# Attention softmax pipeline: building of the diagonal reciprocal matrices moved from GpSimd to ScalarE, and VectorE's per-unit steps reordered

A Trainium2 kernel in raw Bass, reviewed for correctness before it was run.

## The reference

~~~python
import functools
import jax, jax.numpy as jnp
from jax import lax
import numpy as np
D_MODEL = 1024
BATCH = 1
SEQ = 512
DEPTH = 2
DEC_BATCH = 1
DEC_SEQ = 64
PAST_LEN = 256
CHUNK = 64
Q_BLOCK = 128
N_HEADS = 8
Q_LORA = 256
KV_LORA = 128
NOPE_DIM = 64
ROPE_DIM = 32
V_DIM = 64
QK_DIM = NOPE_DIM + ROPE_DIM
ATTN_W = N_HEADS * V_DIM
POOL_W = D_MODEL - ATTN_W
POOL_WINDOWS = (2, 4, 8, 16)
POOL_GROUPS = len(POOL_WINDOWS)
POOL_GC = POOL_W // POOL_GROUPS
POOL_HIST = max(POOL_WINDOWS) - 1
IN_W = Q_LORA + KV_LORA + ROPE_DIM + POOL_W
MIX_W = ATTN_W + POOL_W
D_FF = 128 * ((8 * D_MODEL // 3 + 127) // 128)
N_EXPERTS = 8
TOP_K = 2
D_EXPERT = D_FF // 2
N_DENSE = (DEPTH + 1) // 2
N_MOE = DEPTH // 2
ROPE_THETA = 10000.0
EPS = 1e-6
ATTN_SCALE = QK_DIM ** -0.5
NEG_INF = -1e30
kernel_name = 'hymba_mla_pool_stream_step'
def rms_norm(x, g):
    xf = x.astype(jnp.float32)
    y = xf * lax.rsqrt(jnp.mean(xf * xf, axis=-1, keepdims=True) + EPS)
    return (y * g.astype(jnp.float32)).astype(x.dtype)
def rope_tables(pos0, T):
    pos = jnp.arange(T, dtype=jnp.float32) + pos0
    inv = 1.0 / (ROPE_THETA ** (jnp.arange(0, ROPE_DIM, 2, dtype=jnp.float32) / ROPE_DIM))
    ang = pos[:, None] * inv[None, :]
    return jnp.cos(ang), jnp.sin(ang)
def apply_rope(x, cos, sin):
    extra = x.ndim - 3
    shp = (1, cos.shape[0]) + (1,) * extra + (cos.shape[1],)
    c = cos.reshape(shp)
    s = sin.reshape(shp)
    xf = x.astype(jnp.float32)
    half = ROPE_DIM // 2
    x1, x2 = xf[..., :half], xf[..., half:]
    return jnp.concatenate([x1 * c - x2 * s, x1 * s + x2 * c], axis=-1).astype(x.dtype)
def mla_queries(q_lat, p, cos, sin):
    B, T = q_lat.shape[:2]
    q = (rms_norm(q_lat, p['g_q_lat']) @ p['w_uq']).reshape(B, T, N_HEADS, QK_DIM)
    qn = rms_norm(q[..., :NOPE_DIM], p['g_qn_nope'])
    qr = apply_rope(rms_norm(q[..., NOPE_DIM:], p['g_qn_rope']), cos, sin)
    return qn, qr
def mla_cache_rows(kv_lat, kr_raw, p, cos, sin):
    ckv = rms_norm(kv_lat, p['g_kv_lat'])
    kr = apply_rope(rms_norm(kr_raw, p['g_kn_rope']), cos, sin)
    return ckv, kr
def mla_expand(ckv, p):
    B, S = ckv.shape[:2]
    kv = (ckv @ p['w_ukv']).reshape(B, S, N_HEADS, NOPE_DIM + V_DIM)
    kn = rms_norm(kv[..., :NOPE_DIM], p['g_kn_nope'])
    v = kv[..., NOPE_DIM:]
    return kn, v
def attend(qn, qr, kn, kr, v, mask):
    s = (jnp.einsum('bqhd,bkhd->bhqk', qn, kn).astype(jnp.float32)
         + jnp.einsum('bqhr,bkr->bhqk', qr, kr).astype(jnp.float32)) * ATTN_SCALE
    if mask is not None:
        s = jnp.where(mask[None, None], s, NEG_INF)
    prob = jax.nn.softmax(s, axis=-1).astype(v.dtype)
    return jnp.einsum('bhqk,bkhd->bqhd', prob, v)
def prompt_attention(qn, qr, kn, kr, v):
    B, T = qn.shape[:2]
    nb = T // Q_BLOCK
    qn_b = qn.reshape(B, nb, Q_BLOCK, N_HEADS, NOPE_DIM).transpose(1, 0, 2, 3, 4)
    qr_b = qr.reshape(B, nb, Q_BLOCK, N_HEADS, ROPE_DIM).transpose(1, 0, 2, 3, 4)
    key_chunk = jnp.arange(T) // CHUNK
    def block(args):
        qn_i, qr_i, i = args
        q_chunk = (i * Q_BLOCK + jnp.arange(Q_BLOCK)) // CHUNK
        mask = key_chunk[None, :] <= q_chunk[:, None]
        return attend(qn_i, qr_i, kn, kr, v, mask)
    out = lax.map(block, (qn_b, qr_b, jnp.arange(nb)))
    return out.transpose(1, 0, 2, 3, 4).reshape(B, T, ATTN_W)
def pool_mix(u, hist, pos0, w_pool, pool_scale):
    B, T = u.shape[:2]
    ext = jnp.concatenate([hist, u], axis=1)
    ef = ext.astype(jnp.float32)
    cs = jnp.concatenate([jnp.zeros((B, 1, POOL_W), jnp.float32), jnp.cumsum(ef, axis=1)], axis=1)
    pos = jnp.arange(T, dtype=jnp.float32) + pos0
    end = cs[:, POOL_HIST + 1:]
    parts = []
    for g, w in enumerate(POOL_WINDOWS):
        sl = slice(g * POOL_GC, (g + 1) * POOL_GC)
        start = POOL_HIST + 1 - w
        wsum = end[..., sl] - cs[:, start:start + T, sl]
        cnt = jnp.minimum(pos + 1.0, float(w))[None, :, None]
        parts.append(wsum / cnt - ef[:, POOL_HIST:, sl])
    d = jnp.concatenate(parts, axis=-1).astype(u.dtype).reshape(B, T, POOL_GROUPS, POOL_GC)
    y = jnp.einsum('btgc,gcd->btgd', d, w_pool).reshape(B, T, POOL_W) * pool_scale
    return y, ext[:, -POOL_HIST:]
def token_mixer(h, pos0, ckv_past, kr_past, pool_hist, p):
    B, T = h.shape[:2]
    z = h @ p['w_in']
    o1 = Q_LORA
    o2 = o1 + KV_LORA
    o3 = o2 + ROPE_DIM
    q_lat, kv_lat, kr_raw, u = z[..., :o1], z[..., o1:o2], z[..., o2:o3], z[..., o3:]
    cos, sin = rope_tables(pos0, T)
    qn, qr = mla_queries(q_lat, p, cos, sin)
    ckv_new, kr_new = mla_cache_rows(kv_lat, kr_raw, p, cos, sin)
    if ckv_past is None:
        kn, v = mla_expand(ckv_new, p)
        attn = prompt_attention(qn, qr, kn, kr_new, v)
        pool_hist = jnp.zeros((B, POOL_HIST, POOL_W), u.dtype)
    else:
        ckv_all = jnp.concatenate([ckv_past, ckv_new], axis=1)
        kr_all = jnp.concatenate([kr_past, kr_new], axis=1)
        kn, v = mla_expand(ckv_all, p)
        attn = attend(qn, qr, kn, kr_all, v, None).reshape(B, T, ATTN_W)
    pool_out, pool_new = pool_mix(u, pool_hist, pos0, p['w_pool'], p['pool_scale'])
    y = jnp.concatenate([attn, pool_out], axis=-1) @ p['w_out']
    return y, ckv_new, kr_new, pool_new
def swiglu(h, wg, wu, wd):
    return (jax.nn.silu(h @ wg) * (h @ wu)) @ wd
def moe_swiglu(h, w_router, b_router, wg, wu, wd):
    logits = (h @ w_router).astype(jnp.float32) + b_router.astype(jnp.float32)
    top_v, top_i = lax.top_k(logits, TOP_K)
    top_w = jax.nn.softmax(top_v, axis=-1)
    comb = jnp.sum(jax.nn.one_hot(top_i, N_EXPERTS, dtype=jnp.float32) * top_w[..., None],
                   axis=-2).astype(h.dtype)
    out = jnp.zeros_like(h)
    for e in range(N_EXPERTS):
        out = out + comb[..., e:e + 1] * swiglu(h, wg[e], wu[e], wd[e])
    return out
def trunk_layer(x, c, pos0, ckv_past, kr_past, pool_hist, p, ffn):
    mod = jax.nn.silu(c) @ p['w_ada'] + p['b_ada']
    sh1, sc1, g1, sh2, sc2, g2 = [m[:, None, :] for m in jnp.split(mod, 6, axis=-1)]
    h = rms_norm(x, p['g_mix']) * (1.0 + sc1) + sh1
    y, ckv_new, kr_new, pool_new = token_mixer(h, pos0, ckv_past, kr_past, pool_hist, p)
    x = x + g1 * y
    h = rms_norm(x, p['g_ffn']) * (1.0 + sc2) + sh2
    x = x + g2 * ffn(h)
    return x, ckv_new, kr_new, pool_new
def setup_inputs(seed: int = 0) -> dict:
    key = jax.random.key(seed)
    ks = jax.random.split(key, 31)
    f32 = jnp.float32
    D = D_MODEL
    def nrm(k, shape, scale=1.0):
        return jax.random.normal(k, shape, f32) * scale
    def gain(k, shape):
        return 1.0 + 0.05 * jax.random.normal(k, shape, f32)
    return {
        'x_prompt': nrm(ks[0], (BATCH, SEQ, D)),
        'x_sample': nrm(ks[1], (DEC_BATCH, DEC_SEQ, D)),
        'c_prompt': nrm(ks[2], (BATCH, D)),
        'c_sample': nrm(ks[3], (DEC_BATCH, D)),
        'cache_ckv': nrm(ks[4], (DEPTH, DEC_BATCH, PAST_LEN, KV_LORA)),
        'cache_krope': nrm(ks[5], (DEPTH, DEC_BATCH, PAST_LEN, ROPE_DIM)),
        'state_pool': nrm(ks[6], (DEPTH, DEC_BATCH, POOL_HIST, POOL_W)),
        'g_mix': gain(ks[7], (DEPTH, D)),
        'g_ffn': gain(ks[8], (DEPTH, D)),
        'w_ada': nrm(ks[9], (DEPTH, D, 6 * D), D ** -0.5),
        'b_ada': nrm(ks[10], (DEPTH, 6 * D), 0.02),
        'w_in': nrm(ks[11], (DEPTH, D, IN_W), D ** -0.5),
        'g_q_lat': gain(ks[12], (DEPTH, Q_LORA)),
        'g_kv_lat': gain(ks[13], (DEPTH, KV_LORA)),
        'w_uq': nrm(ks[14], (DEPTH, Q_LORA, N_HEADS * QK_DIM), Q_LORA ** -0.5),
        'w_ukv': nrm(ks[15], (DEPTH, KV_LORA, N_HEADS * (NOPE_DIM + V_DIM)), KV_LORA ** -0.5),
        'g_qn_nope': gain(ks[16], (DEPTH, NOPE_DIM)),
        'g_qn_rope': gain(ks[17], (DEPTH, ROPE_DIM)),
        'g_kn_nope': gain(ks[18], (DEPTH, NOPE_DIM)),
        'g_kn_rope': gain(ks[19], (DEPTH, ROPE_DIM)),
        'w_pool': nrm(ks[20], (DEPTH, POOL_GROUPS, POOL_GC, POOL_GC), POOL_GC ** -0.5),
        'pool_scale': gain(ks[21], (DEPTH, POOL_W)),
        'w_out': nrm(ks[22], (DEPTH, MIX_W, D), MIX_W ** -0.5),
        'w_ffn_gate': nrm(ks[23], (N_DENSE, D, D_FF), D ** -0.5),
        'w_ffn_up': nrm(ks[24], (N_DENSE, D, D_FF), D ** -0.5),
        'w_ffn_down': nrm(ks[25], (N_DENSE, D_FF, D), D_FF ** -0.5),
        'w_router': nrm(ks[26], (N_MOE, D, N_EXPERTS), D ** -0.5),
        'b_router': nrm(ks[27], (N_MOE, N_EXPERTS), 0.01),
        'w_exp_gate': nrm(ks[28], (N_MOE, N_EXPERTS, D, D_EXPERT), D ** -0.5),
        'w_exp_up': nrm(ks[29], (N_MOE, N_EXPERTS, D, D_EXPERT), D ** -0.5),
        'w_exp_down': nrm(ks[30], (N_MOE, N_EXPERTS, D_EXPERT, D), D_EXPERT ** -0.5),
    }
def reference(x_prompt, x_sample, c_prompt, c_sample, cache_ckv, cache_krope, state_pool,
              g_mix, g_ffn, w_ada, b_ada, w_in, g_q_lat, g_kv_lat, w_uq, w_ukv,
              g_qn_nope, g_qn_rope, g_kn_nope, g_kn_rope, w_pool, pool_scale, w_out,
              w_ffn_gate, w_ffn_up, w_ffn_down, w_router, b_router,
              w_exp_gate, w_exp_up, w_exp_down):
    xp, xs = x_prompt, x_sample
    ckv_p, kr_p, pool_p = [], [], []
    ckv_s, kr_s, pool_s = [], [], []
    for l in range(DEPTH):
        p = {
            'g_mix': g_mix[l], 'g_ffn': g_ffn[l], 'w_ada': w_ada[l], 'b_ada': b_ada[l],
            'w_in': w_in[l], 'g_q_lat': g_q_lat[l], 'g_kv_lat': g_kv_lat[l],
            'w_uq': w_uq[l], 'w_ukv': w_ukv[l],
            'g_qn_nope': g_qn_nope[l], 'g_qn_rope': g_qn_rope[l],
            'g_kn_nope': g_kn_nope[l], 'g_kn_rope': g_kn_rope[l],
            'w_pool': w_pool[l], 'pool_scale': pool_scale[l], 'w_out': w_out[l],
        }
        j = l // 2
        if l % 2 == 0:
            ffn = functools.partial(swiglu, wg=w_ffn_gate[j], wu=w_ffn_up[j], wd=w_ffn_down[j])
        else:
            ffn = functools.partial(moe_swiglu, w_router=w_router[j], b_router=b_router[j],
                                    wg=w_exp_gate[j], wu=w_exp_up[j], wd=w_exp_down[j])
        xp, a, b, cc = trunk_layer(xp, c_prompt, 0, None, None, None, p, ffn)
        xs, d, e, f = trunk_layer(xs, c_sample, PAST_LEN, cache_ckv[l], cache_krope[l],
                                  state_pool[l], p, ffn)
        ckv_p.append(a)
        kr_p.append(b)
        pool_p.append(cc)
        ckv_s.append(d)
        kr_s.append(e)
        pool_s.append(f)
    return (xp, xs,
            jnp.stack(ckv_p), jnp.stack(kr_p), jnp.stack(pool_p),
            jnp.stack(ckv_s), jnp.stack(kr_s), jnp.stack(pool_s))
_drawn_inputs = setup_inputs
def setup_inputs(seed=0):
    import zlib
    import numpy as np
    out = dict(_drawn_inputs(seed))
    spreads = {}
    factors = {'g_qn_rope': 8.0, 'b_router': 6.15, 'g_qn_nope': 2.926, 'g_kn_nope': 5.362}
    for name, (base, spread) in spreads.items():
        noise = np.random.default_rng([zlib.crc32(name.encode()), seed]).standard_normal(out[name].shape)
        drawn = base * np.exp(spread * noise) if base else spread * noise
        out[name] = __import__('jax').numpy.asarray(drawn.astype(out[name].dtype))
    for name, factor in factors.items():
        out[name] = (out[name] * factor).astype(out[name].dtype)
    return out
~~~

## The kernel before

This version deadlocked:

~~~text
DeadlockException: Deadlock detected!
simulate(): machine quiescent with 21 timeline(s) still parked — deadlock:
  core 0 I-12721: parked on SemWait { wait: SyncWait { sync_type: semaphore, id: 161, ant_name: Some("max_done"), wait_mode: sem_ge_imm, wait_value: Some(4), wait_reg: None }, receive_overhead_ns: 4 }
  core 0 I-1533: parked on DeviceAcquire { device: Engine { engine: PE, component: WAIT_STAGE }, role: OTHER, parts: DeviceParts { mask: 65535, mode: 0 } }
  core 0 I-1533: parked on SemWait { wait: SyncWait { sync_type: semaphore, id: 164, ant_name: Some("diag_done"), wait_mode: sem_ge_imm, wait_value: Some(1), wait_reg: None }, receive_overhead_ns: 29 }
  core 0 I-1535: parked on DeviceAcquire { device: Engine { engine: PE, component: WAIT_STAGE }, role: OTHER, parts: DeviceParts { mask: 65535, mode: 0 } }
  core 0 I-15547: parked on SemWait { wait: SyncWait { sync_type: semaphore, id: 165, ant_name: Some("pT_done"), wait_mode: sem_ge_imm, wait_value: Some(1), wait_reg: None }, receive_overhead_ns: 7 }
  core 0 I-15549: parked on DeviceAcquire { device: Engine { engine: DVE, component: WAIT_STAGE }, role: OTHER, parts: DeviceParts { mask: 65535, mode: 0 } }
  core 0 I-15551: parked on DeviceAcquire { device: Engine { engine: DVE, component: WAIT_STAGE }, role: OTHER, parts: DeviceParts { mask: 65535, mode: 0 } }
  core 0 I-15553: parked on DeviceAcquire { device: Engine { engine: DVE, component: WAIT_STAGE }, role: OTHER, parts: DeviceParts { mask: 65535, mode: 0 } }
[cut]
~~~

Parts that the change does not touch are left out, as marked.

~~~python
from contextlib import ExitStack
import concourse.bass as bass
from concourse import mybir
ALU = mybir.AluOpType
ACT = mybir.ActivationFunctionType
F32 = mybir.dt.float32
U32 = mybir.dt.uint32
F32R = mybir.dt.float32r
AX = mybir.AxisListType
P = 128
D = 1024
KD = D // P
T_P, T_S = 512, 64
T = T_P + T_S
HALF = T // 2
DEPTH = 2
PAST = 256
CHUNK = 64
NH = 8
Q_LORA, KV_LORA = 256, 128
NOPE, ROPE, VD = 64, 32, 64
QK = NOPE + ROPE
LAT = Q_LORA + KV_LORA + ROPE
POOL_G = 4
HIST = 15
N_EXP = 8
F_EXP = 1408
KF = F_EXP // P
W_GU = (512, 512, 384)
W_DN = 512
GRP_T = 3
GRP = GRP_T * P
MAX_OVER = 2
N_LIST = N_EXP + MAX_OVER + 1
MOE_SLOTS = 6
MOE_SLOT = 2048
V_END = 2 * 3 * MOE_SLOT
N_TURNS = (KF + 1) // 2
DENSE_UNITS = 2 * KF + 2 * KD
NORM_T = 96
NORM_N = T // NORM_T
N_DENSE_PARTS = 2
EPS = 1e-6
SCALE = QK ** -0.5
NEG = -1e30
TILES = [(t * P, min(P, T - t * P)) for t in range((T + P - 1) // P)]
KEYS = T_P + PAST + T_S
KTILES = [(t * P, min(P, KEYS - t * P)) for t in range((KEYS + P - 1) // P)]
NT, NKT = len(TILES), len(KTILES)
EXT = HIST + T_P + HIST + T_S
S_AT = HIST + T_P
SLOTS = 5
SLOT = 2 * KF * P
ADA_W = 256
ADA_PARTS = KD // 2
ADA_JOBS = 6 * DEPTH
EXP_N = KF + KD // 2
UNITS = [(i, h) for i in range(NT) for h in range(NH)]
MASKS = T_P // P
QKM = QK + MASKS
S_BUF, P_BUF, T_BUF = 3, 3, 2
EXPERT_UNITS = [(w, c, j) for c in range(3) for w in "gu" for j in range(2)]
EXPERT_UNITS += [("d", 0, 0), ("d", 0, 1), ("d", 1, 0), ("d", 1, 1), ("d", 0, 2), ("d", 1, 2)]
UNITS_G = len(EXPERT_UNITS)
# ... lines 65 to 67 left out
UNIT_COLS = [unit_rows(u)[0] * unit_rows(u)[1] for u in range(UNITS_G)]
UNIT_AT = [sum(UNIT_COLS[:u]) for u in range(UNITS_G)]
PAIR_AT = {5: 0, 7: 1, 9: 2, 11: 3, 13: 4, 14: 5}
ROWS_AT = {15: 0, 16: 1, 17: 2}
def ada_slot(n):
    return n % SLOTS if n < 2 * ADA_PARTS else 1 + n % 2 if n < 20 else 1 + n % 3 if n < 30 else 1 + (n + 1) % 4
CHUNKS = [("ada", n, ada_slot(n)) for n in range(2 * ADA_PARTS)]
# ... lines 75 to 79 left out
SLOT_OF = {(kind, n): s for kind, n, s in CHUNKS}
FILL_OF = {(kind, n): [x[2] for x in CHUNKS[:i + 1]].count(s) for i, (kind, n, s) in enumerate(CHUNKS)}
PREVIOUS = {(kind, n): next(((k, m) for k, m, r in reversed(CHUNKS[:i]) if r == s), None) for i, (kind, n, s) in enumerate(CHUNKS)}
EVENTS = [e for n in range(2 * ADA_PARTS, ADA_JOBS * ADA_PARTS)
          for e in ([("chunk", n), ("turn", n // ADA_PARTS)] if n % ADA_PARTS == ADA_PARTS - 1 else [("chunk", n)])]
PLACES = [("t", t) for t in range(NT)]
# ... lines 86 to 91 left out
U_PARTS = [(0, KD)] + [(i, n) for i, halves in enumerate((2, 2, 1, 2, 1, 2, 1), 1) for n in [KD // halves] * halves]
U_AT = {j: (i, [p for p, _ in U_PARTS[:j]].count(i) * n, n) for j, (i, n) in enumerate(U_PARTS)}
U_COPIES = (1, 2, 1, 2, 1, 2, 1, 2)
DIFF_AT = {u: b for b, u in enumerate((8, 14, 20, 26))}
ADA_AT = {step: [e for e, at in zip(EVENTS, STEPS) if at == step] for step in STEPS}
def build(nc, d, o):
    with ExitStack() as ctx:
        def sb(name, shape, dt=F32):
            return ctx.enter_context(nc.sbuf_tensor(name, shape, dt))
        def sem(name):
            return ctx.enter_context(nc.semaphore(name))
        PS = ctx.enter_context(nc.psum_tensor("PS", [P, 8, 512], F32))
# ... lines 104 to 153 left out
        def msb(name, shape, dt=F32):
            return mixer_only.enter_context(nc.sbuf_tensor(name, shape, dt))
# ... lines 156 to 158 left out
        V = work[:, NH * (T + KEYS):].rearrange("p (t n) -> p t n", t=NKT)
# ... lines 160 to 188 left out
        def dsb(name, shape):
            return dense_only.enter_context(nc.sbuf_tensor(name, shape, F32R))
# ... lines 191 to 256 left out
        PARTS = N_DENSE_PARTS
        row_dst = nc.dram_tensor("h_rows", (T, D), F32, kind="Internal").ap()
        y_dst = nc.dram_tensor("y_slots", ((N_LIST - 1) * GRP, D), F32, kind="Internal").ap()
        list_dst = nc.dram_tensor("slot_list", (N_LIST * GRP, 1), U32, kind="Internal").ap()
# ... lines 261 to 267 left out
        ROUNDS = [0, 1, 2, 2 + N_DENSE_PARTS, 3 + N_DENSE_PARTS]
        ROW_BANK, FIRST_BANK = (4, 2, 6, 4, 2), (6, 4, 6)
        U_BANK, Q_BANK, O_BANK, POOL_BANK = 6, (2, 0), (5, 6), (1, 2, 0, 7)
        QKT = NT + NKT
        CONSTS = 19
# ... lines 273 to 282 left out
        def _(sp):
# ... lines 284 to 321 left out
            sp.dma_start(cT[:], d["c"]).then_inc(c_in, 16)
            sp.dma_start(ident[:], d["ident"]).then_inc(c_in, 16)
            for n in range(SLOTS):
                fill_ada(n)
# ... lines 326 to 416 left out
        def _(pe):
# ... lines 418 to 458 left out
            def mixer(l):
# ... lines 460 to 550 left out
                def pool_groups(i):
                    b, h = i // 2, i % 2
                    pe.wait_ge(d_done, POOL_G * l + b + 1)
                    if i == 0:
                        pe.wait_ge(exp_done, U * (l + 1))
                        pe.wait_ge(*((wpool_in, 16) if l else (const_in, 16 * CONSTS)))
                        pe.wait_ge(mod_done, ADA_JOBS)
                    if i >= len(POOL_BANK):
                        pe.wait_ge(pool_copied, 2 * POOL_G * l + i - len(POOL_BANK) + 1)
                    pe.matmul(PS[:, POOL_BANK[i % 4], 0:HALF], wpool[:, b * P:(b + 1) * P], dT[:, b, h * HALF:(h + 1) * HALF],
                              start=True, stop=True).then_inc(pool_done, 1)
                U = len(UNITS)
                pe.wait_ge(mask_in, 16 * (l + 1))
                pe.wait_ge(v_copied, NKT * (l + 1))
                def scores(u):
                    i, h = UNITS[u]
                    at, n = TILES[i]
                    k0, nk = (0, at + P) if i < 4 else (T_P, PAST + T_S)
                    if u >= S_BUF:
                        pe.wait_ge(exp_done, U * l + u - S_BUF + 1)
                    pe.matmul(PS[0:n, u % S_BUF, 0:nk], qT[:, h, at:at + n], kT[:, h, k0:k0 + nk], start=True, stop=True).then_inc(s_done, 1)
                def key_blocks(i):
                    return [(b, b, P) for b in range(i + 1)] if i < 4 else [(b, 4 + b, KTILES[4 + b][1]) for b in range(3)]
                def probs_turn(u):
                    i, h = UNITS[u]
                    n = TILES[i][1]
                    pe.wait_ge(diag_done, U * l + u + 1)
                    if u >= T_BUF:
                        pe.wait_ge(pT_copied, U * l + u - T_BUF + 1)
                    for b, kb, nk in key_blocks(i):
                        mm = pe.matmul(PS[0:nk, S_BUF + u % T_BUF, b * P:b * P + n], prob[0:n, u % S_BUF, b * P:b * P + nk],
                                       diag[0:n, u % S_BUF, 0:n], start=True, stop=True)
                    mm.then_inc(pT_done, 1)
                def values(u):
                    i, h = UNITS[u]
                    at, n = TILES[i]
                    pe.wait_ge(pT_copied, U * l + u + 2)
                    if h == 0 and i >= 2:
                        pe.wait_ge(o_copied, NT * l + i - 1)
                    kb_ = key_blocks(i)
                    for m, (b, kb, nk) in enumerate(kb_):
                        for j in range(2):
                            mm = pe.matmul(PS[j * VD:(j + 1) * VD, O_BANK[i % 2], h // 2 * P:h // 2 * P + n], V[0:nk, kb, (h + j) * VD:(h + j + 1) * VD],
                                           probT[0:nk, (u + j) % P_BUF, b * P:b * P + n], start=(m == 0), stop=(m == len(kb_) - 1))
                            if m == len(kb_) - 1:
                                mm.then_inc(pv_done, 1)
                for u in range(U + 4):
# ... lines 598 to 620 left out
            def ffn(l):
                def products(g, bank, h, q, k, a_hi, a_lo, n):
                    W_hi, W_lo = [v[:, q * P:(q + 1) * P] for v in dense_buffers(g)]
                    hi, lo = a_hi[:, k, h * HALF:(h + 1) * HALF], a_lo[:, k, h * HALF:(h + 1) * HALF]
                    for t, (w_, x_) in enumerate(((W_hi, hi), (W_hi, lo), (W_lo, hi))):
                        mm = pe.matmul(PS[:, bank + h, 0:HALF], w_, x_, start=(k == 0 and t == 0), stop=(k == n - 1 and t == 2))
                    return mm
# ... lines 628 to 635 left out
                for e in range(N_DENSE_PARTS):
                    for u in range(2 if e == 0 else 0, DENSE_UNITS):
# ... lines 638 to 656 left out
                        for h in range(2):
                            for q, k in enumerate(ks):
                                mm = products(g, bank, h, q, k, a_hi, a_lo, n)
                        mm.then_inc(dense_unit, 1)
            def turn_rows():
                def turn_row(t, k):
                    at, n = TILES[t]
                    b = ROW_BANK[t]
                    return pe.transpose(PS[0:n, b + k // 4, (k % 4) * P:(k % 4 + 1) * P], hT[:, k, at:at + n], ident[:])
                def row_tile(t):
                    if t >= 3:
# ... lines 668 to 691 left out
                pe.wait_ge(lg_copied, 2)
                for t, (at, n) in enumerate(TILES):
                    mm = pe.matmul(PS[0:n, 0, t * N_EXP:(t + 1) * N_EXP], rstd[:, at:at + n], fold[:], start=True, stop=True)
                mm.then_inc(lg_done, 1)
# ... lines 696 to 706 left out
            def turn_first(t):
# ... lines 708 to 710 left out
                for k in range(KD):
                    mm = pe.transpose(PS[:, FIRST_BANK[t] + k // 4, (k % 4) * P:(k % 4 + 1) * P], hg[:, t, k * P:(k + 1) * P], ident[:])
                mm.then_inc(g_T, 1)
            def turn_group(i, t):
                pe.wait_ge(gathered, i * 16 * GRP_T)
                pe.wait_ge(g_lo, i * GRP_T + t)
                for k in range(KD):
                    mm = pe.transpose(PS[:, 6 + k // 4, (k % 4) * P:(k % 4 + 1) * P], hg[:, t, k * P:(k + 1) * P], ident[:])
                mm.then_inc(g_T, 1)
            def group(i):
                n = pe.value_load(tab[0:1, bass.ds(i, 1)], min_val=1, max_val=GRP_T)
                def turn_pair(t, q):
                    for f in range(2 * q, min(2 * q + 2, KF)):
                        c, b = f // 4, f % 4
                        mm = pe.transpose(PS[:, 6 + f % 2, t * P:(t + 1) * P], mg[:, c % 2, t, b * P:(b + 1) * P], ident[:])
                    return mm
                for u, (w, c, j) in enumerate(EXPERT_UNITS):
                    if u in PAIR_AT:
                        q = PAIR_AT[u]
# ... lines 730 to 751 left out
                    def body(t):
# ... lines 753 to 758 left out
                        for q in range(rows):
                            k = 4 * j + q
                            hi, lo = a_hi[:, k, t * P:(t + 1) * P], a_lo[:, k, t * P:(t + 1) * P]
                            W_hi, W_lo = w_hi[:, u % 3, q * cols:(q + 1) * cols], w_lo[:, u % 3, q * cols:(q + 1) * cols]
                            for r, (x_, w_) in enumerate(((hi, W_hi), (hi, W_lo), (lo, W_hi))):
                                mm = pe.matmul(PS[:, first_bank + t, 0:cols], x_, w_, start=(k == 0 and r == 0), stop=(k == last and r == 2))
                        return mm
# ... lines 766 to 769 left out
            def experts():
# ... lines 771 to 782 left out
                pe.wait_ge(weighed, 2 * NT)
                for t, (at, n) in enumerate(TILES):
                    pe.wait_ge(back_in[t], 32)
                    if t >= 4:
# ... lines 787 to 807 left out
        def _(act):
# ... lines 809 to 843 left out
            def norm(n):
# ... lines 845 to 847 left out
                act.wait_ge(ms_done, n + 1)
                act.activation(rms[:, 0, :], PS[0:NORM_T, 6, 0:NORM_N], ACT.Sqrt, bias=eps[0:NORM_T, :], scale=1.0 / D).then_inc(rms_done, 1)
                act.wait_ge(mod_done, 6 * l + 3 * which + 2)
                act.wait_ge(amod_done, n + 1)
                for k in range(KD):
                    act.wait_ge(hn_done, KD * n + k + 1)
                    act.activation(hT[:, k, 0:T_P], hT[:, k, 0:T_P], ACT.Identity, bias=mod[:, l, 24 * which + k, 0:1],
                                   scale=amod[:, l, which, k, 0:1]).then_inc(h_prompt, 1)
                    if n == 1 and k:
                        act.wait_ge(h_prompt, KD * n + k)
# ... lines 858 to 871 left out
            def mixer(l):
                for t, (at, n) in enumerate(TILES):
                    act.wait_ge(z_done, NT * l + t + 1)
                    if t >= 2 or l > 0:
                        act.wait_ge(kr_done, NT * l + t - 1)
                    b = t % 2
                    for j, (c0, w) in enumerate(((0, Q_LORA), (Q_LORA, KV_LORA), (Q_LORA + KV_LORA, ROPE))):
                        chain.step(act.activation(sq[0:n, b, c0:c0 + w], PS[0:n, b, c0:c0 + w], ACT.Square,
                                                  scale=float(w) ** -0.5, accum_out=stat[0:n, b, j:j + 1]))
                    chain.sync()
                    act.activation(rst[0:n, b, 0:3], stat[0:n, b, 0:3], ACT.Sqrt, bias=eps[0:n, :]).then_inc(z_stat, 1)
# ... lines 883 to 899 left out
                for j in range(QKT):
# ... lines 901 to 905 left out
                    if j < NT:
                        act.activation(sq[0:n, j % 2, :].rearrange("p (h n) -> p h n", h=2), PS[0:n, b0:b0 + 2, 0:384],
                                       ACT.Square).then_inc(qk_sq, 1)
                    else:
                        act.activation(sq[0:n, j % 2, 0:512], PS[0:n, b0, :], ACT.Square).then_inc(qk_sq, 1)
                        act.copy(V[0:n, j - NT, :], PS[0:n, b0 + 1, :]).then_inc(v_copied, 1)
                    act.wait_ge(qk_sum, QKT * l + j + 1)
                    chain.step(act.activation(rst[0:n, j % 2, 0:8], stat[0:n, j % 2, 0:8], ACT.Sqrt, bias=eps[0:n, :], scale=1.0 / NOPE))
                    act.activation(rst[0:n, j % 2, 8:16], stat[0:n, j % 2, 8:16], ACT.Sqrt, bias=eps[0:n, :],
                                   scale=1.0 / ROPE).then_inc(qk_rms, 1)
                    ada_here(l, "q", j)
                    if j in U_AT and j and sum(U_AT[j][1:]) == KD:
                        pool_rows(U_AT[j][0])
                    if j >= 1:
                        heads_out(l, j - 1)
                    ada_here(l, "r", j)
                heads_out(l, QKT - 1)
                def pool_groups(i):
                    b, h = i // 2, i % 2
                    act.wait_ge(pool_done, 2 * POOL_G * l + i + 1)
                    act.activation(hT[:, 4 + b, h * HALF:(h + 1) * HALF], PS[:, POOL_BANK[i % 4], 0:HALF], ACT.Copy,
                                   scale=pscale[:, l, b:b + 1]).then_inc(pool_copied, 1)
                U = len(UNITS)
                def outputs(i):
                    at, n = TILES[i]
                    act.wait_ge(pv_done, U * l + NH * (i + 1))
                    act.copy(hT[:, 0:4, at:at + n], PS[:, O_BANK[i % 2], :].rearrange("p (b t) -> p b t", b=4)[:, :, 0:n]).then_inc(o_copied, 1)
                for u in range(U):
                    i, h = UNITS[u]
                    at, n = TILES[i]
                    nk = at + P if i < 4 else PAST + T_S
                    act.wait_ge(max_done, U * l + u + 1)
                    if u >= S_BUF:
                        act.wait_ge(pT_done, U * l + u - S_BUF + 1)
                    if h == 0 and i >= 2:
                        act.wait_ge(rsum_done, U * l + NH * (i - 1))
                    act.activation(prob[0:n, u % S_BUF, 0:nk], PS[0:n, u % S_BUF, 0:nk], ACT.Exp, bias=nmax[0:n, u % S_BUF:u % S_BUF + 1],
                                   accum_out=psumr[0:n, i % 2, h:h + 1]).then_inc(exp_done, 1)
                    if u >= NH + 5 and (u - 5) % NH == 0:
                        outputs((u - 5) // NH - 1)
                    ada_here(l, "a", u)
                for i in range(2 * POOL_G):
                    pool_groups(i)
                outputs(NT - 1)
            def latents_out(l, t):
                at, n = TILES[t]
                kat = at if t < 4 else T_P + PAST
                act.wait_ge(lat_T, NT * l + t + 1)
                for b in range(2):
                    chain.step(act.activation(qlT[:, b, at:at + n], PS[:, 2 + t % 2, b * P:b * P + n], ACT.Copy, scale=glat[:, l, b:b + 1]))
                if l == 1 and t == 0:
                    act.wait_ge(out_sem, 16 * 6)
                act.activation(ckvT[:, kat:kat + n], PS[:, 2 + t % 2, 2 * P:2 * P + n], ACT.Copy, scale=glat[:, l, 2:3]).then_inc(lat_done, 1)
            def heads_out(l, j):
                at, n = TILES[j] if j < NT else KTILES[j - NT]
                dst = (qT if j < NT else kT)[0:QK, :, at:at + n]
                for h in range(2):
                    act.wait_ge(qk_T, 2 * (QKT * l + j) + h + 1)
                    src = PS[0:QK, 4 + (2 * j + h) % 2, :].rearrange("p (b t) -> p b t", b=4)[:, :, 0:n]
                    act.activation(dst[:, 4 * h:4 * h + 4, :], src, ACT.Copy,
                                   scale=g96[:, l, (0 if j < NT else 1):(1 if j < NT else 2)]).then_inc(qk_copied, 1)
            def ffn(l):
                for e in range(N_DENSE_PARTS):
                    for u in range(DENSE_UNITS):
                        if e and u == 0:
                            square_dense(e - 1, KD - 1)
                        g = e * DENSE_UNITS + u
                        if 3 <= g + 1 < N_DENSE_PARTS * DENSE_UNITS:
                            split_dense(g + 1)
# ... lines 975 to 1026 left out
            def experts():
                act.wait_ge(lg_done, 1)
                act.copy(rstd[:, 0:HALF], PS[:, 0, 0:HALF]).then_inc(lg_copied, 1)
                for t, (at, n) in enumerate(TILES):
                    act.wait_ge(rows_T, t + 1)
                    b0 = ROW_BANK[t]
# ... lines 1033 to 1063 left out
        def _(dve):
# ... lines 1065 to 1087 left out
            def norm(n):
                dve.wait_ge(rms_done, n + 1)
                dve.reciprocal(rms[:, 1, :], rms[:, 0, :]).then_inc(rinv_done, 1)
                dve.wait_ge(rb_done, n + 1)
                for k in range(KD):
# ... lines 1093 to 1122 left out
            def rotate(dst, src, tab, t, n, heads):
# ... lines 1124 to 1126 left out
                A, B = ropeA[0:n, 0:heads, :], ropeB[0:n, 0:heads, :]
# ... lines 1128 to 1132 left out
            def mixer(l):
                for t, (at, n) in enumerate(TILES):
                    b = t % 2
                    dve.wait_ge(z_stat, NT * l + t + 1)
                    chain.step(dve.reciprocal(rst[0:n, b, 0:3], rst[0:n, b, 0:3]))
                    chain.sync()
                    if t >= 2:
                        dve.wait_ge(lat_T, NT * l + t - 1)
                    chain.step(dve.tensor_scalar(tok[0:n, b, 0:Q_LORA], PS[0:n, b, 0:Q_LORA], rst[0:n, b, 0:1], None, ALU.mult))
                    dve.tensor_scalar(tok[0:n, b, Q_LORA:Q_LORA + KV_LORA], PS[0:n, b, Q_LORA:Q_LORA + KV_LORA], rst[0:n, b, 1:2],
                                      None, ALU.mult).then_inc(zn_done, 1)
                    chain.step(dve.tensor_scalar(ropeX[0:n, 0, :], PS[0:n, b, Q_LORA + KV_LORA:LAT], rst[0:n, b, 2:3], None, ALU.mult))
                    chain.sync()
                    kt = t if t < 4 else NKT - 1
# ... lines 1147 to 1163 left out
                for j in range(QKT):
# ... lines 1165 to 1177 left out
                    dve.wait_ge(qk_rms, QKT * l + j + 1)
                    chain.step(dve.reciprocal(rst[0:n, b, :], rst[0:n, b, :]))
                    chain.sync()
                    rows = tok[0:n, b, :].rearrange("p (h c) -> p h c", h=NH)
# ... lines 1182 to 1196 left out
                U = len(UNITS)
                def largest(u):
                    i, h = UNITS[u]
                    at, n = TILES[i]
                    nk = at + P if i < 4 else PAST + T_S
                    dve.wait_ge(s_done, U * l + u + 1)
                    dve.tensor_reduce(nmax[0:n, u % S_BUF:u % S_BUF + 1], PS[0:n, u % S_BUF, 0:nk], AX.X, ALU.max,
                                      negate=True).then_inc(max_done, 1)
                def copy_probs(u):
                    i, h = UNITS[u]
                    n = TILES[i][1]
                    dve.wait_ge(pT_done, U * l + u + 1)
                    if u >= P_BUF:
                        dve.wait_ge(pv_done, U * l + u - P_BUF + 1)
                    src, dst = PS[:, S_BUF + u % P_BUF, :], probT[:, u % P_BUF, :]
                    if i < 4:
                        w = (i + 1) * P
                        dve.tensor_copy(dst[:, 0:w], src[:, 0:w]).then_inc(pT_copied, 1)
                    else:
                        v = lambda b, n_, lo, hi: b[0:n_, lo * P:hi * P].rearrange("p (b t) -> p b t", t=P)[:, :, 0:n]
                        chain.step(dve.tensor_copy(v(dst, P, 0, 2), v(src, P, 0, 2)))
                        dve.tensor_copy(v(dst, T_S, 2, 3), v(src, T_S, 2, 3)).then_inc(pT_copied, 1)
                def reciprocal(u):
                    i, h = UNITS[u]
                    n = TILES[i][1]
                    dve.wait_ge(exp_done, U * l + u + 1)
                    if h == 0 and i >= 2:
                        dve.wait_ge(diag_done, U * l + NH * (i - 1))
                    dve.reciprocal(rsum[0:n, i % 2, h:h + 1], psumr[0:n, i % 2, h:h + 1]).then_inc(rsum_done, 1)
                for u in range(U + 3):
                    if u < U:
                        largest(u)
                    if 2 <= u < U + 2:
                        copy_probs(u - 2)
                    if 1 <= u < U + 1:
                        reciprocal(u - 1)
                    if u in DIFF_AT:
                        pool_diff(DIFF_AT[u])
                    ada_here(l, "a", u)
                for m in range(KD):
                    dve.wait_ge(y_done, KD * l + m + 1)
                    add_gated(2 * (m % 3), l, m, 16, x_done)
                    if m:
                        sum_squares(2 * l + 1, m - 1)
                    if l == 0 and 4 <= m < 7:
                        split_dense(m - 4)
                    if l == 1 and m == KD - 1:
                        split_unit(0, 0)
                sum_squares(2 * l + 1, KD - 1)
            def route():
                dve.wait_ge(lg_done, 1)
                dve.tensor_copy(rstd[:, HALF:T], PS[:, 1, 0:HALF]).then_inc(lg_copied, 1)
                dve.wait_ge(lg_done, 2)
                v = PS[:, 0, 0:NT * N_EXP].rearrange("p (t e) -> p t e", t=NT)
                brb = br[:].unsqueeze(1).to_broadcast([P, 4, N_EXP])
                chain.step(dve.tensor_tensor(logit[:, 0:4, :], v[:, 0:4, :], brb, ALU.add))
                chain.step(dve.tensor_tensor(logit[0:T_S, 4, :], v[0:T_S, 4, :], br[0:T_S, :], ALU.add))
                chain.sync()
                for t in range(NT):
                    chain.step(dve.max(top[:, t, :], logit[:, t, :]))
                chain.sync()
                for t in range(NT):
                    chain.step(dve.max_index(topi[:, t, :], top[:, t, :], logit[:, t, :]))
# ... lines 1260 to 1284 left out
                for j in range(4):
                    chain.step(dve.tensor_scalar(over[:, j, :], cnt, float((j + 1) * P), None, ALU.is_gt))
                chain.sync()
                big = over[:, 2, :]
# ... lines 1289 to 1294 left out
                chain.sync()
                chain.step(dve.tensor_scalar(over[:, 5, :], over[:, 5, :], float(GRP), None, ALU.mult))
                chain.step(dve.tensor_scalar(pos_e[:, 0], rank[:, 0:NT, :], float(GRP), None, ALU.is_ge))
                chain.step(dve.tensor_tensor(pos_e[:, 1], rank[:, 0:NT, :], each(econst[:, 1, :]), ALU.add))
                chain.sync()
# ... lines 1300 to 1321 left out
                chain.sync()
                chain.step(dve.tensor_scalar(tabf[:, 13:14], tabf[:, 12:13], float(N_EXP), None, ALU.add))
                chain.sync()
                dve.tensor_copy(tab[:, 0:14], tabf[:, 0:14]).then_inc(tab_ready, 1)
                dve.wait_ge(top_done, 1)
                chain.step(dve.tensor_scalar(tw[:, :, 2:3], tw[:, :, 1:2], 1.0, None, ALU.add))
                chain.sync()
                chain.step(dve.reciprocal(tw[:, :, 3:4], tw[:, :, 2:3]))
                chain.sync()
                chain.step(dve.tensor_tensor(tw[:, :, 2:3], tw[:, :, 1:2], tw[:, :, 3:4], ALU.mult))
# ... lines 1332 to 1365 left out
            def experts():
# ... lines 1367 to 1377 left out
                with dve.If(n_over > 0):
                    group(N_EXP)
                    with dve.If(n_over > 1):
                        group(N_EXP + 1)
                for t, (at, n) in enumerate(TILES):
                    for j in range(2):
                        dve.tensor_scalar(weigh[0:n, t, j, 0:n], ident[0:n, 0:n], tw[0:n, t, 3 - j:4 - j], None, ALU.mult).then_inc(weighed, 1)
                for t in range(NT):
                    add_back(t)
# ... lines 1387 to 1436 left out
            for l in range(DEPTH):
                norm(2 * l)
                if l == 0:
                    dve.wait_ge(const_in, 16 * CONSTS)
                    dve.memset(g96[NOPE:QK, :, :], 1.0).then_inc(gains_set, 1)
                    dve.wait_ge(gains_set, 1)
                    dve.tensor_scalar(g96[:, :, 0], g96[:, :, 0], SCALE, None, ALU.mult).then_inc(gains_set, 1)
                mixer(l)
                norm(2 * l + 1)
                ffn(l) if l == 0 else experts()
        @block.gpsimd
        def _(pool):
            chain = Chain(pool, pool_chain)
            def tables(l):
                if l:
                    pool.wait_ge(qk_norm, QKT)
                hr = ROPE // 2
                for j, tab in enumerate((qtab, ktab)):
                    for half, lo, hi in ((0, 0, ROPE), (1, 0, hr), (1, hr, ROPE)):
                        ga, gb = (lo, hi) if half == 0 else (hr - lo, hr - lo + hr)
                        pool.tensor_tensor(tab[:, half, :, lo:hi], cs[:, half, :, lo:hi],
                                           grow[:, l, j, ga:gb].unsqueeze(1).to_broadcast([P, NT, hi - lo]), ALU.mult).then_inc(tab_done, 1)
            def norm(n):
                l, which = n // 2, n % 2
                pool.wait_ge(mod_done, 6 * l + 3 * which + 2)
                pool.wait_ge(amod_done, n + 1)
                for k in range(KD):
                    pool.wait_ge(hn_done, KD * n + k + 1)
                    pool.tensor_scalar(hT[:, k, T_P:T], hT[:, k, T_P:T], amod[:, l, which, k, 1:2], mod[:, l, 24 * which + k, 1:2],
                                       ALU.mult, ALU.add).then_inc(h_sample, 1)
            def windows(l):
                pool.wait_ge(setup, l + 1)
                pool.wait_ge(past_in, 64 * (l + 1))
                for b in range(POOL_G):
                    pool.wait_ge(u_copied, 3 * (POOL_G * l + b + 1))
                    if b >= 1 or l:
                        pool.wait_ge(d_done, POOL_G * l + b)
                    src = uE[:, b, :]
                    for i in range(b + 1):
                        dst = win[:, (b + b - i) % 2, :]
                        step = 1 << i
                        lo = 2 * step - 1
                        chain.step(pool.tensor_tensor(dst[:, lo:EXT], src[:, lo:EXT], src[:, lo - step:EXT - step], ALU.add))
                        chain.sync()
                        src = dst
                    pool.tensor_tensor(src[:, HIST:HIST + 16], src[:, HIST:HIST + 16], ptab[:, b, :], ALU.mult).then_inc(win_done, 1)
            def reciprocals(l):
                U = len(UNITS)
                for u, (i, h) in enumerate(UNITS):
                    n = TILES[i][1]
                    pool.wait_ge(rsum_done, U * l + u + 1)
                    if u >= S_BUF:
                        pool.wait_ge(pT_done, U * l + u - S_BUF + 1)
                    pool.tensor_scalar(diag[0:n, u % S_BUF, 0:n], ident[0:n, 0:n], rsum[0:n, i % 2, h:h + 1], None, ALU.mult).then_inc(diag_done, 1)
            def rope_keys(l):
                for j in range(NKT):
                    n = KTILES[j][1]
                    jj = j + NT
                    pool.wait_ge(qk_T, 2 * (QKT * l + jj - 1))
                    rows = tok[0:n, jj % 2, :].rearrange("p (h c) -> p h c", h=NH)
                    pool.tensor_copy(rows[:, :, NOPE:QK], kr[0:n, j:j + 1, :].to_broadcast([n, NH, ROPE])).then_inc(krc_done, 1)
            pool.memset(zeros[:], 0.0).then_inc(zero_set, 1)
            pool.memset(slot_tok[:], 0).then_inc(zero_set, 1)
            pool.wait_ge(zero_set, 2)
            pool.dma_start(list_dst.rearrange("(p g) o -> p (g o)", p=P), slot_tok[:]).then_inc(y_stored, 16)
            for l in range(DEPTH):
                norm(2 * l)
                if l == 0:
                    pool.wait_ge(const_in, 16 * CONSTS)
                tables(l)
                rope_keys(l)
                windows(l)
                reciprocals(l)
                norm(2 * l + 1)
            pool.wait_ge(rows_T, NT)
            pool.wait_ge(rows_stored, 16 * NT)
            for t in range(GRP_T):
                pool.wait_ge(tok0_done, t + 1)
                pool.indirect_dma_start(hg[:, t, :], None, row_dst, bass.IndirectOffsetOnAxis(group_tok[:, t:t + 1], 0)).then_inc(first_in[t], 16)
            pool.wait_ge(y_cleared, 16)
            pool.wait_ge(y_stored, 16)
            pool.wait_ge(pos_done, 1)
            for k in range(2):
                for t, (at, n) in enumerate(TILES):
                    pool.indirect_dma_start(list_dst, bass.IndirectOffsetOnAxis(pos[0:n, k, t:t + 1], 0), tok_u[0:n, t:t + 1],
                                            None).then_inc(scattered, 16)
            def gather(i):
                pool.tensor_copy(group_tok[:], slot_tok[:, bass.ds(i * GRP_T, GRP_T)]).then_inc(gtok_done, 1)
                pool.wait_ge(gtok_done, i)
                n = pool.value_load(tab[0:1, bass.ds(i - 1, 1)], min_val=1, max_val=GRP_T)
                for t in range(GRP_T):
                    pool.indirect_dma_start(hg[:, t, :], None, row_dst, bass.IndirectOffsetOnAxis(group_tok[:, t:t + 1], 0)).then_inc(gathered, 16)
                return n
            pool.wait_ge(list_in, 16)
            pool.wait_ge(tab_ready, 1)
            with pool.Fori(0, pool.value_load(tab[0:1, 13:14], min_val=N_EXP, max_val=N_EXP + MAX_OVER)) as i:
                pool.wait_ge(g_T, (i + 1) * GRP_T)
                n = gather(i + 1)
                dst = y_dst.rearrange("(g t p) n -> g p t n", t=GRP_T, p=P)[bass.ds(i, 1)].rearrange("a p t n -> (a p) t n")
                with pool.If(n > 1):
# ... lines 1537 to 1543 left out
            pool.value_load(tab[0:1, bass.ds(groups - 1, 1)], min_val=1, max_val=GRP_T)
            for t, (at, n) in enumerate(TILES):
                if t >= 4:
                    pool.wait_ge(back_T, t - 3)
                for k in range(2):
                    pool.indirect_dma_start(found[0:n, t % 4, k, :], None, y_dst, bass.IndirectOffsetOnAxis(pos[0:n, k, t:t + 1], 0)
                                            ).then_inc(back_in[t], 16)
def constants():
    import numpy as np
    inv = (1.0 / (10000.0 ** (np.arange(0, ROPE, 2, dtype=np.float32) / np.float32(ROPE)))).astype(np.float32)
    pos = np.concatenate([np.arange(T_P), PAST + np.arange(T_S), np.zeros(NT * P - T)]).astype(np.float32)
    ang = (pos[:, None] * inv[None, :]).astype(np.float32).astype(np.float64)
    c, s = np.cos(ang), np.sin(ang)
    cs = np.stack([np.concatenate([c, c], 1), np.concatenate([-s, s], 1)]).astype(np.float32)
# ... lines 1558 to 1562 left out
    iota8 = np.tile(np.arange(N_EXP, dtype=np.float32), (P, 1))
    p = np.arange(P)
    before = (p[:, None] < p[None, :]).astype(np.float32)
    e = np.arange(N_EXP)
    econst = np.tile(np.stack([e, GRP * e, N_EXP - 1 - e]).astype(np.float32), (P, 1, 1))
    tok_id = (np.arange(NT)[None, :] * P + p[:, None]).astype(np.float32)
    chunk = np.arange(T_P) // CHUNK
    at = 2 * np.arange(MASKS)[:, None]
    mask_q, mask_k = np.zeros((MASKS, T)), np.zeros((MASKS, KEYS))
    mask_q[:, :T_P] = chunk == at
    mask_k[:, :T_P] = np.where(chunk == at + 1, NEG, 0.0)
    mask = np.concatenate([np.tile(mask_q, NH), np.tile(mask_k, NH)], 1).astype(np.float32)
    return {"chunk_mask": mask, "before": before, "econst": econst, "tok_id": tok_id, "tok_u": tok_id.astype(np.uint32), "fold": (p[:, None] % 32 == e[None, :]).astype(np.float32), "iota": np.tile(p[None, :] + 1.0, (P, 1)).astype(np.float32), "ident": np.eye(P, dtype=np.float32), "cs": np.ascontiguousarray(cs), "ptab": ptab, "iota8": iota8}
def kernel(**inp):
# ... lines 1577 to 1638 left out
    d = {k[3:]: nc.dram_tensor(k, v.shape, mybir.dt.from_np(v.dtype), kind="ExternalInput").ap() for k, v in arrays.items()}
    o = {k: nc.dram_tensor(f"out_{k}", s, F32, kind="ExternalOutput").ap() for k, s in outs.items()}
# ... lines 1641 to 1646 left out
    C = np.ascontiguousarray
    return (C(y[None, :T_P]), C(y[None, T_P:]), C(ckv[:, None, :T_P]), C(kr[:, None, :T_P]), C(pool[0][:, None]),
            C(ckv[:, None, T_P:]), C(kr[:, None, T_P:T]), C(pool[1][:, None]))
~~~

## The change

The earlier version stalled because GpSimd had to finish the pooling windows before it could build any diagonal of softmax reciprocals, and those windows in turn waited on VectorE work queued behind the attention units. The change builds each diagonal on ScalarE as a scaled copy of the identity, one unit behind the exponentials. VectorE now takes the reciprocal of unit u-1 before it copies the transposed probabilities of unit u-2, so the diagonals are ready early and the transposing matmul overlaps the copies. In its loop over the layers GpSimd keeps only the tables, rope keys, windows and norms.

~~~diff
--- before.py
+++ after.py
@@ -929,8 +929,15 @@
                 def outputs(i):
                     at, n = TILES[i]
                     act.wait_ge(pv_done, U * l + NH * (i + 1))
                     act.copy(hT[:, 0:4, at:at + n], PS[:, O_BANK[i % 2], :].rearrange("p (b t) -> p b t", b=4)[:, :, 0:n]).then_inc(o_copied, 1)
+                def diagonal(u):
+                    i, h = UNITS[u]
+                    n = TILES[i][1]
+                    act.wait_ge(rsum_done, U * l + u + 1)
+                    if u >= S_BUF:
+                        act.wait_ge(pT_done, U * l + u - S_BUF + 1)
+                    act.activation(diag[0:n, u % S_BUF, 0:n], ident[0:n, 0:n], ACT.Copy, scale=rsum[0:n, i % 2, h:h + 1]).then_inc(diag_done, 1)
                 for u in range(U):
                     i, h = UNITS[u]
                     at, n = TILES[i]
                     nk = at + P if i < 4 else PAST + T_S
@@ -940,11 +947,14 @@
                     if h == 0 and i >= 2:
                         act.wait_ge(rsum_done, U * l + NH * (i - 1))
                     act.activation(prob[0:n, u % S_BUF, 0:nk], PS[0:n, u % S_BUF, 0:nk], ACT.Exp, bias=nmax[0:n, u % S_BUF:u % S_BUF + 1],
                                    accum_out=psumr[0:n, i % 2, h:h + 1]).then_inc(exp_done, 1)
+                    if u:
+                        diagonal(u - 1)
                     if u >= NH + 5 and (u - 5) % NH == 0:
                         outputs((u - 5) // NH - 1)
                     ada_here(l, "a", u)
+                diagonal(U - 1)
                 for i in range(2 * POOL_G):
                     pool_groups(i)
                 outputs(NT - 1)
             def latents_out(l, t):
@@ -1225,12 +1235,12 @@
                     dve.reciprocal(rsum[0:n, i % 2, h:h + 1], psumr[0:n, i % 2, h:h + 1]).then_inc(rsum_done, 1)
                 for u in range(U + 3):
                     if u < U:
                         largest(u)
+                    if 1 <= u < U + 1:
+                        reciprocal(u - 1)
                     if 2 <= u < U + 2:
                         copy_probs(u - 2)
-                    if 1 <= u < U + 1:
-                        reciprocal(u - 1)
                     if u in DIFF_AT:
                         pool_diff(DIFF_AT[u])
                     ada_here(l, "a", u)
                 for m in range(KD):
@@ -1479,16 +1489,8 @@
                         chain.step(pool.tensor_tensor(dst[:, lo:EXT], src[:, lo:EXT], src[:, lo - step:EXT - step], ALU.add))
                         chain.sync()
                         src = dst
                     pool.tensor_tensor(src[:, HIST:HIST + 16], src[:, HIST:HIST + 16], ptab[:, b, :], ALU.mult).then_inc(win_done, 1)
-            def reciprocals(l):
-                U = len(UNITS)
-                for u, (i, h) in enumerate(UNITS):
-                    n = TILES[i][1]
-                    pool.wait_ge(rsum_done, U * l + u + 1)
-                    if u >= S_BUF:
-                        pool.wait_ge(pT_done, U * l + u - S_BUF + 1)
-                    pool.tensor_scalar(diag[0:n, u % S_BUF, 0:n], ident[0:n, 0:n], rsum[0:n, i % 2, h:h + 1], None, ALU.mult).then_inc(diag_done, 1)
             def rope_keys(l):
                 for j in range(NKT):
                     n = KTILES[j][1]
                     jj = j + NT
@@ -1505,9 +1507,8 @@
                     pool.wait_ge(const_in, 16 * CONSTS)
                 tables(l)
                 rope_keys(l)
                 windows(l)
-                reciprocals(l)
                 norm(2 * l + 1)
             pool.wait_ge(rows_T, NT)
             pool.wait_ge(rows_stored, 16 * NT)
             for t in range(GRP_T):
~~~

## The check

The check is the build for the chip, then a run in the instruction-level simulator with its race detector on. The run must end, and the outputs must be finite and agree with the reference within bounds. The ways it can end:

A. it passes
B. a data race: two accesses to the same memory (SBUF, PSUM or DRAM) that nothing orders, a PSUM bank conflict among them
C. a semaphore race: a wait that different increments can meet, or an increment or clear that is not ordered with a wait and can change what the wait sees
D. deadlock or hang: instructions wait on each other for ever, whether the build finds the cycle, the simulator stops, or the run times out
E. NaN or inf turns up in an output or on the way
F. wrong values: finite, but they differ from the reference by more than the check allows
G. a read of memory that was never written or still holds another tile's data, or an access out of bounds
H. the build refuses the kernel: no space, an operand or instruction that the hardware rules do not allow, or a check of the builder such as low-precision accumulation
I. the chip stops the program with an error

## The review, before the run

**The old deadlock.** GpSimd ran `windows(l)` before `reciprocals(l)`. Window b=1 waits for `d_done`, which VectorE raises at step 8. VectorE was stuck at step 2 on `pT_done` 1, which needed `diag_done` 1 from GpSimd. The change breaks this cycle.

**New progress.** ScalarE trip u runs exp(u), then `diagonal(u - 1)`, which waits for `rsum_done` ≥ u. VectorE raises that in step u, after `largest(u)` and now before `copy_probs(u - 2)`. So diag(0) needs VectorE step 1, turn(0) follows, and step 2's copy(0) is released. exp(3) needs `pT_done` ≥ 1, which is then met. `copy_probs(u)` needs `pv_done` ≥ u-2. For copy(3) that is values(0), which needs only two copies. No cycle is visible, although the PE trip body and the ada steps are not shown.

**Counts.** `diag_done` gets 40 increments per layer from ScalarE: 39 in the loop plus `diagonal(U - 1)`. PE waits up to U*(l+1), which matches. GpSimd's increments are gone, so each semaphore in this loop keeps one producer.

**SBUF buffers, found safe.**
- `diag` and `prob` (3 slots): rewritten after `pT_done` ≥ u-2.
- `rsum` (2 slots): guarded by `diag_done` ≥ NH*(i-1).
- `psumr`: guarded by `rsum_done`.
- `nmax`: ordered through `scores`, which waits for `exp_done`.
- `probT` (3 slots): guarded by `pv_done`.
- `ident`: loaded long before; PE transposes with it upstream of this loop.
- `ACT.Copy` with a pointer scale is already used for `qlT` and `ckvT`.

**PSUM banks of the transposed probabilities: least trusted.** `probs_turn` writes `PS[0:nk, S_BUF + u % T_BUF, ...]`. With `S_BUF, P_BUF, T_BUF = 3, 3, 2` that is bank 3 or 4. `copy_probs` reads `PS[:, S_BUF + u % P_BUF, :]`, which is bank 3, 4 or 5. The two agree only for u mod 6 in {0, 1}:
- u=2: written to 3, read from 5
- u=3: written to 4, read from 3
- u=4: written to 3, read from 4
- u=5: written to 4, read from 5

Bank 5 is `O_BANK[0]`, the accumulator of `values` for tile 0.

The guard in `probs_turn`, `pT_copied` ≥ u-1, covers copies up to u-2 and is sized for two banks. Turn(5) writes bank 4 after copy(3). Copy(4) also reads bank 4, waiting for `pT_done` ≥ 5, that is turn(4), and for `pv_done` ≥ 2.

The remaining chain into turn(5) is `diag_done` ≥ 6, hence `rsum_done` ≥ 6, hence reciprocal(5) in VectorE step 6. Copy(4) now comes after reciprocal(5) in that same step. PE's write and VectorE's read of bank 4, columns 0:128, are therefore unordered. The only `values` call waiting for copy(4) is values(4), which needs `pT_copied` ≥ 6 and so must follow turn(5).

Turn(4) against copy(3) on bank 3 is the same case unless values(2) happens to stand between them. The former step order put copy(u-2) before reciprocal(u-1), which would have serialised this pair; the new order removes that accident.

Bank 5 is exposed too. Copy(2) reads columns 0:128 after turn(2), while values(0) writes those columns after only two copies. If values(0) follows turn(2) on PE, nothing orders them.

The Trainium skill's PSUM page says simultaneous access to one bank and quadrant by two engines is an error even at different columns; here the columns are the same.

**If the race went unreported.** Copy(2) would put attention outputs or old bank contents into `probT`, and copy(3) would take another unit's probabilities. The values would be wrong. Bank 5 was filled earlier by the head transposes on partitions 0:96 only, so an unwritten read giving NaN is possible if nothing hidden wrote the rest.

**Other.** GpSimd runs ahead once `reciprocals` is gone, but `norm` waits for `hn_done` and `windows` for `d_done`. Numerics of the scaled copy are unchanged.

Chances: A 2%, B 74%, C 1%, D 6%, E 5%, F 7%, G 4%, H 1%, I 0%.

Forecast: B.

## The result

The version read memory that it had not written, or went out of bounds.

~~~text
RuntimeError: Attempt to read data for psum tensor PS (id: 1) accessed memory that's partially uninitialized
~~~

## The repair

A later version passed the same check. Against the failing version:

~~~diff
--- before.py
+++ after.py
@@ -1212,19 +1212,19 @@
                     dve.wait_ge(s_done, U * l + u + 1)
                     dve.tensor_reduce(nmax[0:n, u % S_BUF:u % S_BUF + 1], PS[0:n, u % S_BUF, 0:nk], AX.X, ALU.max,
                                       negate=True).then_inc(max_done, 1)
                 def copy_probs(u):
                     i, h = UNITS[u]
                     n = TILES[i][1]
                     dve.wait_ge(pT_done, U * l + u + 1)
                     if u >= P_BUF:
                         dve.wait_ge(pv_done, U * l + u - P_BUF + 1)
-                    src, dst = PS[:, S_BUF + u % P_BUF, :], probT[:, u % P_BUF, :]
+                    src, dst = PS[:, S_BUF + u % T_BUF, :], probT[:, u % P_BUF, :]
                     if i < 4:
                         w = (i + 1) * P
                         dve.tensor_copy(dst[:, 0:w], src[:, 0:w]).then_inc(pT_copied, 1)
                     else:
                         v = lambda b, n_, lo, hi: b[0:n_, lo * P:hi * P].rearrange("p (b t) -> p b t", t=P)[:, :, 0:n]
                         chain.step(dve.tensor_copy(v(dst, P, 0, 2), v(src, P, 0, 2)))
                         dve.tensor_copy(v(dst, T_S, 2, 3), v(src, T_S, 2, 3)).then_inc(pT_copied, 1)
                 def reciprocal(u):
                     i, h = UNITS[u]
~~~

## Why

**The fault.** Writer and reader of the transposed probabilities choose their PSUM bank with different moduli. `probs_turn` writes `PS[0:nk, S_BUF + u % T_BUF, b * P:b * P + n]`. `copy_probs` reads `src, dst = PS[:, S_BUF + u % P_BUF, :], probT[:, u % P_BUF, :]`. With `S_BUF, P_BUF, T_BUF = 3, 3, 2` the writer uses banks 3 and 4, while the reader walks banks 3, 4 and 5.

**How the message comes about.** Units 0 and 1 agree: bank 3, then bank 4. Unit 2 is written to bank 3 (2 % 2 = 0) and read from bank 5 (2 % 3 = 2). It belongs to tile 0, so `w = (i + 1) * P` is 128, and the read covers columns 0:128 on all 128 partitions. `dve.wait_ge(pT_done, U * l + u + 1)` is met by turn(2), but turn(2) filled another bank.

Before the attention loop, the printed code that used bank 5 is the head transposes, read back as `PS[0:QK, 4 + (2 * j + h) % 2, :]`. `QK` is 96, so on that evidence partitions 96:128 of bank 5 were still unwritten in layer 0. A bank written on 96 partitions and read on 128 fits the words "partially uninitialized".

One other printed writer could fill those bytes: values(0), which writes `O_BANK[0]`, that is bank 5, columns 0:128 on all partitions. It waits only for two copies, and nothing in the printed lines forces it to finish before copy(2).

If it did finish first, the next read that takes in unwritten bytes is that of unit 16, the first unit of tile 2, but with the race detector on, unordered pairs such as turn(5) against copy(4) come before it. It is written to bank 3 and read from bank 4 over 384 columns. Columns 256:384 of bank 4 have had only the 96-partition head transposes by then, because earlier odd units reach at most column 256. Turn(17), which would fill those columns, is not ordered before that copy.

**Why it appeared now.** The change under review does not touch either line. In the deadlocked version the parked waits include `diag_done` at 1 and `pT_done` at 1, so no matmul of `probs_turn` had completed and no copy of `copy_probs` had run. Breaking that deadlock let VectorE reach the mismatch.

**The repair.** Its single changed line reads `PS[:, S_BUF + u % T_BUF, :]`, and the destination stays `probT[:, u % P_BUF, :]`. Each copy now reads the bank that its own turn wrote, and the turn writes exactly what is read: blocks 0 to i at full size for the prompt tiles, and 128, 128 and 64 partitions by 64 columns for the last tile. In the printed code of this loop, bank 5 is left to `values`.

This cures the fault; it does not merely quiet the check. The two-bank guard becomes correct: turn(u) waits for `pT_copied` ≥ u-1, so copy(u-2), the last reader of the same bank, is finished. Turn(5) writes bank 4 while copy(4) reads bank 3. The three-slot `probT` and its `pv_done` guard were right already. The repair leaves the ScalarE diagonals and the new VectorE order in place, and that version passed.

**Not settled.** The message names only the tensor `PS`, not a bank or an instruction. The one-line repair that passed pins the fault to this read. Unit 2 is the first mismatched trip, but the run does not prove that unit 2 was the trip that stopped it.

## On a chip

It would do harm on a chip: the copy would put old PSUM contents, attention outputs or another unit's probabilities into `probT`, so the attention would be wrong. The Trainium skill's page "PSUM — Partial Sum Buffer" says that PSUM data persists until overwritten and that two engines on one bank and quadrant at once raise a collision error. The unordered pairs, such as turn(5) against copy(4) on bank 4, could meet that way too; no chip run is shown.

## The review in hindsight

The review named the cause exactly: the `T_BUF` and `P_BUF` moduli, the table of banks for units 2 to 5, and bank 5 as a bank the turns never write. It then chose B at 74% and gave G only 4%.

The step that went wrong is "**If the race went unreported.**" Under that heading it placed "an unwritten read giving NaN is possible if nothing hidden wrote the rest". This assumed that a race would be reported before any unwritten read, without putting the two in order. Its main race, turn(5) against copy(4), lies in VectorE step 6. The first mismatched read, copy(2), lies in step 4 and needs no overlap with another engine to be wrong.

The printed lines gave enough to rate G much higher, though hidden lines could still have written the rest of bank 5. The review itself noted that the head transposes fill bank 5 on partitions 0:96 only, while `dst[:, 0:w]` and `src[:, 0:w]` take all 128. As the message shows, the simulator refuses a PSUM read that takes in unwritten bytes. It also does not wait for a NaN to travel, so the 5% for E belonged with G. The possible order with values(0) was a reason for doubt, but the review used it only to argue for a race.

## What to carry to other kernels

Where a ring of buffers is written by one engine and read by another, compare the modulus in both index expressions and tabulate the slots for the first few trips. A source ring and a destination ring on one line may need different moduli, as PSUM banks and `probT` slots do here. When a mismatch is found, take the first trip that differs and ask which partitions and columns of that slot were ever written, because an unwritten read can stop the run before a later race is reported. A change that removes a deadlock can expose code that the stalled run never reached, so read the untouched lines downstream of the old stall as well.
